# A change to a kernel

A Trainium2 kernel in raw Bass for eight cores. Each change is traced through the code before it is run; then its result is given, and at the end why.

## The inputs

From the reference program:

~~~python
D_MODEL = 1024
BATCH = 8
SEQ = 2048
DEPTH = 1
GRID_W = 64
CTX_LEN = 256
HEAD_DIM = 64
N_HEADS = 16
N_KV_HEADS = 4
GROUP = N_HEADS // N_KV_HEADS
ROPE_AXIS_DIM = HEAD_DIM // 2
ROPE_THETA = 10000.0
Q_BLOCK = 128
N_FGROUPS = 4
FGROUP_DIM = 128
N_BRANCH = 2
Q_W = N_HEADS * HEAD_DIM
KV_W = N_KV_HEADS * HEAD_DIM
F_W = N_FGROUPS * FGROUP_DIM
K_END = Q_W + KV_W
V_END = K_END + KV_W
F_END = V_END + F_W
IN_W = F_END + N_BRANCH * D_MODEL
D_FF = ((8 * D_MODEL // 3 + 255) // 256) * 256
EPS = 1e-6
kernel_name = 'hybrid_gqa_fnet_dit_layer'
def setup_inputs(seed: int = 0) -> dict:
    key = jax.random.key(seed)
    ks = jax.random.split(key, 18)
    def nrm(k, shape, scale):
        return jax.random.normal(k, shape, jnp.float32) * scale
    return {
        'x': nrm(ks[0], (BATCH, SEQ, D_MODEL), 1.0),
        'c': nrm(ks[1], (BATCH, D_MODEL), 1.0),
        'ctx': nrm(ks[2], (BATCH, CTX_LEN, D_MODEL), 1.0),
        'c_ctx': nrm(ks[3], (D_MODEL,), 1.0),
        'w_ada': nrm(ks[4], (DEPTH, D_MODEL, 6 * D_MODEL), 0.5 * D_MODEL ** -0.5),
        'b_ada': nrm(ks[5], (DEPTH, 6 * D_MODEL), 0.01),
        'g_norm_mix': 1.0 + nrm(ks[6], (DEPTH, D_MODEL), 0.1),
        'g_norm_ffn': 1.0 + nrm(ks[7], (DEPTH, D_MODEL), 0.1),
        'w_in': nrm(ks[8], (DEPTH, D_MODEL, IN_W), D_MODEL ** -0.5),
        'b_gate': nrm(ks[9], (DEPTH, N_BRANCH * D_MODEL), 0.1),
        'g_q': 1.0 + nrm(ks[10], (DEPTH, HEAD_DIM), 0.1),
        'g_k': 1.0 + nrm(ks[11], (DEPTH, HEAD_DIM), 0.1),
        'w_attn_proj': nrm(ks[12], (DEPTH, Q_W, D_MODEL), Q_W ** -0.5),
        'w_fourier_proj': nrm(ks[13], (DEPTH, F_W, D_MODEL), F_W ** -0.5),
        'w_o': nrm(ks[14], (DEPTH, D_MODEL, D_MODEL), D_MODEL ** -0.5),
        'w_gate_up': nrm(ks[15], (DEPTH, D_MODEL, 2 * D_FF), D_MODEL ** -0.5),
        'w_down': nrm(ks[16], (DEPTH, D_FF, D_MODEL), D_FF ** -0.5),
        'g_final': 1.0 + nrm(ks[17], (D_MODEL,), 0.1),
    }
~~~

## The kernel

This version passes the check below. Parts that the changes do not touch are left out, as marked.

~~~python
import numpy as np
import ml_dtypes
import concourse.bass as bass
import concourse.mybir as mybir
from concourse.bass_utils import run_bass_kernel_spmd
F32 = mybir.dt.float32
BF16 = mybir.dt.bfloat16
U8 = mybir.dt.uint8
AF = mybir.ActivationFunctionType
ALU = mybir.AluOpType
AX = mybir.AxisListType
D = 1024
S = 2048
CTX = 256
NT = S // 128
NCT = CTX // 128
NKT = NT + NCT
HD = 64
# ... lines 19 to 25 left out
class View:
    __slots__ = ("ap", "sp", "lo", "hi")
    def __init__(self, ap, sp, lo, hi):
        self.ap, self.sp, self.lo, self.hi = ap, sp, lo, hi
class _Node:
    __slots__ = ("id", "eng", "kind", "fn", "cost", "preds", "succs", "npend", "ready", "start", "finish",
                 "pos", "inc", "num", "dma", "nbytes", "is_output", "tk", "prio", "mode")
    def __init__(self, id_, eng, kind, fn, cost):
        self.id, self.eng, self.kind, self.fn, self.cost = id_, eng, kind, fn, cost
# ... lines 35 to 43 left out
        self.nbytes = 0
        self.is_output = False
        self.tk = None
# ... lines 47 to 52 left out
class Tracker:
    ENGS = ("pe", "act", "dve", "pool", "sp")
    LAT = {"pe": 390.0, "act": 190.0, "dve": 190.0, "pool": 300.0, "sp": 100.0}
# ... lines 56 to 68 left out
    def _edges(self, n, reads, writes):
        is_dma = n.kind == "dma"
        for v in reads:
            for r in self.recs[v.sp]:
                if r.lo < v.hi and v.lo < r.hi and (r.kind == "w" or (v.sp == "ps" and r.node.eng != n.eng)):
                    self._edge(r.node, n, is_dma)
        for v in writes:
            for r in self.recs[v.sp]:
# ... lines 77 to 88 left out
    def _record(self, n, reads, writes):
        for v in writes:
            lst = self.recs[v.sp]
            lst[:] = [r for r in lst if not (v.lo <= r.lo and r.hi <= v.hi)]
            lst.append(_Rec(v.lo, v.hi, "w", n))
        for v in reads:
            self.recs[v.sp].append(_Rec(v.lo, v.hi, "r", n))
# ... lines 96 to 112 left out
    def dma(self, qname, pool, out_ap, in_ap, reads=(), writes=(), is_output=False, nbytes=0):
        n = _Node(len(self.nodes), qname, "dma", None, 900.0 if qname == "pool" else 100.0)
        n.dma = (out_ap, in_ap, pool)
        n.nbytes = nbytes
# ... lines 117 to 122 left out
    def schedule(self):
        import heapq
        for n in self.nodes:
            n.npend = len(n.preds)
            for p in n.preds:
                p.succs.append(n)
        free = {e: 0.0 for e in self.ENGS}
        wait_h = {e: [] for e in self.ENGS}
# ... lines 131 to 137 stand in the diff
        remaining = len(self.nodes)
        while remaining:
            best = None
            for e in self.ENGS:
                wh, rh = wait_h[e], run_h[e]
                while wh and wh[0][0] <= free[e]:
                    _, i, nd = heapq.heappop(wh)
                    heapq.heappush(rh, (nd.prio, i, nd))
# ... lines 146 to 153 left out
            st, _, e, from_run = best
            n = None
            if e == "pe":
                top = run_h[e][0][2] if from_run else wait_h[e][0][2]
                if top.prio >= self.LOW:
                    soon = [it for it in wait_h[e][:40] if it[2].prio < self.LOW and it[0] <= st + self.AHEAD_NS]
                    if soon:
# ... lines 161 to 163 left out
                        st, _, n = it
            if n is None:
                if from_run:
                    _, _, n = heapq.heappop(run_h[e])
                else:
                    _, _, n = heapq.heappop(wait_h[e])
            if e == "pe" and n.mode != pe_mode:
                pe_mode = n.mode
                st += self.SWITCH_NS
# ... lines 173 to 181 stand in the diff
            n.pos = len(order[e])
            order[e].append(n)
            remaining -= 1
            for sc in n.succs:
                if n.kind == "dma":
                    lat = 100.0
                elif sc.eng == n.eng:
                    lat = 80.0 if sc.preds[n] else 0.0
# ... lines 190 to 199 left out
    def emit_plan(self):
        plan = {e: [] for e in self.ENGS}
        pools = {p: dict(n=k, vals=[0] * k, last=[None] * k, rr=0) for p, k in self.npools.items()}
        for e in self.ENGS:
            for n in self.order[e]:
                if n.kind == "dma":
# ... lines 206 to 210 left out
                    n.tk = (n.dma[2], si, p["vals"][si], prev)
                    p["last"][si] = n
        out_nodes = []
        for e in self.ENGS:
            seen = {}
            pl = plan[e]
            def wait_on(p):
                if p.kind == "dma":
                    pool, si, val, _ = p.tk
# ... lines 220 to 230 left out
            for n in self.order[e]:
# ... lines 232 to 234 left out
                if n.kind == "dma":
                    prev = n.tk[3]
# ... lines 237 to 242 left out
        for n in out_nodes:
            pool, si, val, _ = n.tk
            if seen.get((pool, si), -1) < val:
                seen[(pool, si)] = val
                plan["sp"].append(("wait_dma", pool, si, val))
# ... lines 248 to 254 left out
    def replay_one(self, nc, name, h, sems, dma_sems):
        for it in self.plan[name]:
# ... lines 257 to 262 left out
            else:
                n = it[1]
                if n.kind == "dma":
                    out_ap, in_ap, pool = n.dma
                    h.dma_start(out=out_ap, in_=in_ap).then_inc(dma_sems[pool][n.tk[1]], 16)
# ... lines 268 to 271 left out
def build(debug=False):
    nc = bass.Bass("TRN2", target_bir_lowering=False)
    K = Tracker()
    K.add_pool("sp", 8)
# ... lines 276 to 282 left out
    badac_d = din("b_ada_col", [128, 48])
    bada_d = din("b_ada", [6 * D])
    gcols_d = din("gcols", [128, 32])
    gq_d = din("g_q", [HD])
    gk_d = din("g_k", [HD])
    gfin_d = din("g_final", [D])
    wq_d = din("w_q", [2, 128, 4096])
    wkv_d = din("w_kv", [128, 4096])
    wf_d = din("w_f", [128, 4096])
# ... lines 292 to 295 left out
    ident_d = din("ident", [128, 128], BF16)
    ropek_d = din("rope_k", [128, NKT * 128])
    ropeq_d = din("rope_q", [4, 128, 512])
    cs_d = din("dft_cs", [128, 256], BF16)
# ... lines 300 to 306 left out
    SB = es.enter_context(nc.sbuf_tensor("SB", [128, SB_BYTES], U8))
    PS = es.enter_context(nc.psum_tensor("PS", [128, 4096], F32))
    sems = {n: es.enter_context(nc.semaphore("s_" + n)) for n in ("pe", "act", "dve", "pool", "sp")}
    dma_sems = {p: [es.enter_context(nc.semaphore("d_%s%d" % (p, i))) for i in range(8)] for p in ("sp", "pool")}
    esz = {F32: 4, BF16: 2, U8: 1}
    KB = 1024
    def sb(off, dt, shape, p0=0, p1=128):
        off = int(off)
        n = int(np.prod(shape))
        nb = n * esz[dt]
        assert off + nb <= SB_BYTES, (off, nb)
        ap = SB[p0:p1, off:off + nb].bitcast(dt)
        if len(shape) == 2:
            ap = ap.rearrange("p (a b) -> p a b", a=shape[0])
        elif len(shape) == 3:
            ap = ap.rearrange("p (a b c) -> p a b c", a=shape[0], b=shape[1])
        elif len(shape) == 4:
            ap = ap.rearrange("p (a b c d) -> p a b c d", a=shape[0], b=shape[1], c=shape[2])
        return View(ap, "sb", off, off + nb)
    def bank(b, nb=1):
        return View(PS[:, b * 512:(b + nb) * 512], "ps", b * 2048, (b + nb) * 2048)
    def bank_bf(b):
        return View(PS[:, b * 512:(b + 1) * 512].bitcast(BF16), "ps", b * 2048, (b + 1) * 2048)
    def sub(v, ap):
        return View(ap, v.sp, v.lo, v.hi)
    def rng(v, ap, elo, ehi, es_):
        return View(ap, v.sp, v.lo + elo * es_, v.lo + ehi * es_)
# ... lines 334 to 352 left out
    def mm(out, lhsT, rhs, start, stop):
        return K.op("pe", lambda h: h.matmul(out.ap, lhsT=lhsT.ap, rhs=rhs.ap, start=start, stop=stop),
                    reads=[lhsT, rhs], writes=[out], cost=max(30.0, 2.0 + 0.418 * fsz(rhs)))
    def mms(parts, mode=0, cost=None):
        def fn(h):
            for o_, l_, r_, st_, sp_ in parts:
                ins = h.matmul(o_.ap, lhsT=l_.ap, rhs=r_.ap, start=st_, stop=sp_)
            return ins
        if cost is None:
            cost = sum(max(30.0, 2.0 + 0.418 * fsz(p[2])) for p in parts)
        reads, seen = [], set()
        for p in parts:
            for v in (p[1], p[2]):
                if (v.sp, v.lo, v.hi) not in seen:
                    seen.add((v.sp, v.lo, v.hi))
                    reads.append(v)
        writes, seen = [], set()
        for p in parts:
            if (p[0].lo, p[0].hi) not in seen:
                seen.add((p[0].lo, p[0].hi))
                writes.append(p[0])
        return K.op("pe", fn, reads=reads, writes=writes, cost=cost, mode=mode)
    def half(b, h):
        lo = b * 2048
        return View(PS[h * 64:(h + 1) * 64, b * 512:(b + 1) * 512], "ps", lo, lo + 2048)
    def group(b, nk, lhs, rhs, more=False):
        for k in range(nk):
            mm(bank(b), lhs(k), rhs(k), k == 0, k == nk - 1 and not more)
    def trs(pairs, ident):
        def fn(h):
            for o_, i_ in pairs:
                ins = h.transpose(out=o_.ap, in_=i_.ap, identity=ident.ap)
            return ins
        return K.op("pe", fn, reads=[p[1] for p in pairs] + [ident], writes=[p[0] for p in pairs], cost=64.0 * len(pairs))
    def act(out, in_, func, scale=1.0, bias=None, accum=None, late=0):
        reads = flat([in_])
        kw = {}
        if isinstance(scale, View):
            reads.append(scale)
            kw["scale"] = scale.ap
        else:
            kw["scale"] = float(scale)
        if isinstance(bias, View):
            reads.append(bias)
            kw["bias"] = bias.ap
        elif bias is not None:
            kw["bias"] = float(bias)
        writes = [out]
        if accum is not None:
            writes.append(accum)
            kw["accum_out"] = accum.ap
        return K.op("act", lambda h: h.activation(out=out.ap, in_=in_.ap, func=func, **kw),
                    reads=reads, writes=writes, cost=ecost("act", in_), late=late)
    def tt(eng, out, a, b, op, per=1.04, late=0):
        return K.op(eng, lambda h: h.tensor_tensor(out=out.ap, in0=a.ap, in1=b.ap, op=op),
                    reads=[a, b], writes=[out], cost=(1600.0 if op == ALU.pow else ecost(eng, out, per)), late=late)
    def ts(eng, out, a, s1, op0, s2=None, op1=None, per=0.55, late=0):
        reads = [a]
        a1 = s1.ap if isinstance(s1, View) else float(s1)
        if isinstance(s1, View):
            reads.append(s1)
        a2 = None
        if s2 is not None:
            a2 = s2.ap if isinstance(s2, View) else float(s2)
            if isinstance(s2, View):
                reads.append(s2)
        if op1 is None:
            return K.op(eng, lambda h: h.tensor_scalar(out=out.ap, in0=a.ap, scalar1=a1, scalar2=None, op0=op0),
                        reads=reads, writes=[out], cost=ecost(eng, out, per), late=late)
        return K.op(eng, lambda h: h.tensor_scalar(out=out.ap, in0=a.ap, scalar1=a1, scalar2=a2, op0=op0, op1=op1),
                    reads=reads, writes=[out], cost=ecost(eng, out, per), late=late)
    def stt(eng, out, a, s, b, op0, op1, late=0):
        reads = [a, b]
        sa = s.ap if isinstance(s, View) else float(s)
        if isinstance(s, View):
            reads.append(s)
        return K.op(eng, lambda h: h.scalar_tensor_tensor(out=out.ap, in0=a.ap, scalar=sa, in1=b.ap, op0=op0, op1=op1),
                    reads=reads, writes=[out], cost=ecost(eng, out), late=late)
    def cp(eng, out, in_, outs=None, late=0):
        w = outs if outs is not None else [out]
        if eng == "act":
            return K.op("act", lambda h: h.copy(out=out.ap, in_=in_.ap), reads=[in_], writes=w, cost=ecost("act", in_), late=late)
        return K.op(eng, lambda h: h.tensor_copy(out=out.ap, in_=in_.ap), reads=[in_], writes=w, cost=ecost(eng, out), late=late)
# ... lines 436 to 439 left out
    def reduce_sum(out, in_):
        return K.op("dve", lambda h: h.tensor_reduce(out=out.ap, in_=in_.ap, axis=AX.X, op=ALU.add),
                    reads=[in_], writes=[out], cost=ecost("dve", in_))
    def load(dst, src_ap, q="sp", after=()):
        return K.dma(q, q, dst.ap, src_ap, reads=list(after), writes=[dst], nbytes=(dst.hi - dst.lo) * 128)
    def spill(dst, src):
        return K.dma("sp", "sp", dst.ap, src.ap, reads=[src], writes=[dst], nbytes=(src.hi - src.lo) * 128)
    def refill(dst, src):
        return K.dma("sp", "sp", dst.ap, src.ap, reads=[src], writes=[dst], nbytes=(dst.hi - dst.lo) * 128)
    def loadw(dst, src_ap, after=()):
        return K.dma("pool", "pool", dst.ap, src_ap, reads=list(after), writes=[dst], nbytes=fsz(dst) * 128 * 4)
    def store(dst_ap, src, is_output=True):
        return K.dma("sp", "sp", dst_ap, src.ap, reads=[src], is_output=is_output, nbytes=(src.hi - src.lo) * 128)
    c_o = 0
    ident = sb(c_o, BF16, (128,)); c_o += 256
    cond = sb(c_o, F32, (8, 2)); c_o += 64
    scond = sb(c_o, BF16, (8, 2)); c_o += 32
    badac = sb(c_o, F32, (48,)); c_o += 192
    gcols = sb(c_o, F32, (32,)); c_o += 128
    modraw = sb(c_o, F32, (4, 8, 2)); c_o += 256
    modc = sb(c_o, F32, (6, 8)); c_o += 192
# ... lines 461 to 463 left out
    gq_bc = sb(c_o, F32, (64,)); c_o += 256
    gk_bc = sb(c_o, F32, (64,)); c_o += 256
    cs_t = sb(c_o, BF16, (256,)); c_o += 512
    fx_t = sb(c_o, BF16, (4, 1)); c_o += 32
    ones = sb(c_o, BF16, (2, 128)); c_o += 512
    scond_bc = sb(c_o, BF16, (8, 128)); c_o += 2048
# ... lines 470 to 472 left out
    hT = sb(13.5 * KB, BF16, (4, 8, 512))
    qT = sb(45.5 * KB, BF16, (4, 8, 512))
    kT = sb(77.5 * KB, BF16, (2, NKT * 128))
    V = sb(86.5 * KB, BF16, (NKT, 256))
    NPT = 6
    PTs = [sb((95.5 + 2 * i) * KB, BF16, (1024,)) for i in range(NPT)]
    NSUM = 7
    sums = [sb((107.5 + 2 * i) * KB, BF16, (1024,)) for i in range(NSUM)]
    ptmp = sb(121.5 * KB, BF16, (1024,))
    ptmp_f = sb(121.5 * KB, F32, (512,))
    xs = sb(123.5 * KB, F32, (512,))
    rd = sb(125.5 * KB, F32, (512,))
    attnTs = [sb((127.5 + 8 * i) * KB, BF16, (8, 512)) for i in range(4)]
# ... lines 486 to 503 stand in the diff
    memset("dve", ones, 0.0)
# ... lines 505 to 515 stand in the diff
    def ada_load(s_, v, hf):
        loadw(s_, wada_d[v * 2 + hf].rearrange("p (k n) -> p k n", k=8))
    def ada_cols(s_, vi, hf, b):
        v = (0, 1, 3, 4)[vi]
        pc = bank(b)
        for cc in range(4):
            mms([(sub(pc, pc.ap[:, cc * 2:cc * 2 + 2]), sub(s_, s_.ap[:, k, cc * 128:(cc + 1) * 128]),
                  sub(scond, scond.ap[:, k, :]), k == 0, k == 7) for k in range(8)], cost=8 * 62.0)
        c0 = v * 8 + hf * 4
        tt("dve", rng(modraw, modraw.ap[:, vi, hf * 4:hf * 4 + 4, :], vi * 16 + hf * 8, vi * 16 + hf * 8 + 8, 4),
# ... lines 526 to 570 stand in the diff
        act(dst, dst, AF.Exp, scale=-0.5)
    def rstd(dst, ms, n=1):
        ts("pool", dst, ms, EPS, ALU.add)
        tt("pool", dst, dst, sub(mhalf, mhalf.ap[:, 0:n]), ALU.pow)
    def hsl(t, k):
        if t >= NT:
            o = (t - NT) * 128
            return rng(hcT, hcT.ap[:, k, o:o + 128], k * 256 + o, k * 256 + o + 128, 2)
        o = (t // 4) * 4096 + k * 512 + (t % 4) * 128
        return rng(hT, hT.ap[:, t // 4, k, (t % 4) * 128:(t % 4) * 128 + 128], o, o + 128, 2)
    def hchunk(tb, k):
        o = tb * 4096 + k * 512
        return rng(hT, hT.ap[:, tb, k, :], o, o + 512, 2)
    bank_i = [0]
    bank_set = [list(range(8))]
    def next_bank():
        b = bank_set[0][bank_i[0] % len(bank_set[0])]
# ... lines 588 to 614 stand in the diff
                m = 2
            ts("dve", v, v, rng(modc, modc.ap[:, m, k:k + 1], m * 8 + k, m * 8 + k + 1, 4), ALU.mult,
               rng(modc, modc.ap[:, m + 1, k:k + 1], m * 8 + 8 + k, m * 8 + 9 + k, 4), ALU.add, per=0.27)
# ... lines 618 to 655 stand in the diff
        cp("act", sub(qT, qT.ap[:, qb, hf * 4:hf * 4 + 4, tl * 128:(tl + 1) * 128]),
           sub(pk, pk.ap[:, 0:512].rearrange("p (c t) -> p c t", c=4)),
           outs=[rng(qT, qT.ap, o, o + 128, 2) for o in (qb * 4096 + (hf * 4 + c) * 512 + tl * 128 for c in range(4))])
    slot_i = [0]
    def wslot(shape):
        s_ = sb(slot_o[slot_i[0] % 2], BF16, shape)
        slot_i[0] += 1
        return s_
    groups = []
    def add_group(minqb, atoms, fn, need, *key):
        groups.append((minqb, atoms, fn, need) + key)
    fb = sb(143.5 * KB, F32, (2048,))
    eo = sb(135.5 * KB, F32, (2, 1024))
    FA = sb(159.5 * KB, BF16, (4, 4, 512))
    G = View(qT.ap[:, 0:2, :, :].rearrange("p q c t -> p (q c t)").rearrange("p (a b c d) -> p a b c d", a=4, b=4, c=4), "sb", qT.lo, qT.lo + 16 * KB)
    Wfs = {}
    def rev(v, lo, n):
# ... lines 673 to 679 stand in the diff
        b = next_bank()
        group(b, 8, lambda k: sub(w, w.ap[:, k, fg * 128:fg * 128 + 128]), lambda k: hchunk(tb, k))
        t0 = tb * 512
        cp("act" if tb % 2 else "dve", rng(fb, fb.ap[:, t0:t0 + 512], t0, t0 + 512, 4), bank(b))
        if tb < 3:
            return
        ev = sub(eo, eo.ap[:, 0, :])
        od = sub(eo, eo.ap[:, 1, :])
        L = 40
        tt("dve", sub(ev, ev.ap[:, 1:1024]), sub(fb, fb.ap[:, 1:1024]), rev(fb, 2047, 1023), ALU.add, late=L)
        tt("dve", sub(od, od.ap[:, 1:1024]), sub(fb, fb.ap[:, 1:1024]), rev(fb, 2047, 1023), ALU.subtract, late=L)
        far = lambda a: rng(FA, FA.ap[:, fg, a, :], (fg * 4 + a) * 512, (fg * 4 + a + 1) * 512, 2)
        f0, f1 = sub(fb, fb.ap[:, 0:1]), sub(fb, fb.ap[:, 1024:1025])
        tt("dve", sub(far(0), FA.ap[:, fg, 0, 0:1]), f0, f1, ALU.add, late=L)
        tt("dve", sub(far(1), FA.ap[:, fg, 1, 0:1]), f0, f1, ALU.subtract, late=L)
        tt("dve", sub(far(0), FA.ap[:, fg, 0, 1:512]), sub(ev, ev.ap[:, 1:512]), rev(ev, 1023, 511), ALU.add, late=L)
        tt("dve", sub(far(1), FA.ap[:, fg, 1, 1:512]), sub(ev, ev.ap[:, 1:512]), rev(ev, 1023, 511), ALU.subtract, late=L)
        tt("dve", sub(far(2), FA.ap[:, fg, 2, 1:512]), sub(od, od.ap[:, 1:512]), rev(od, 1023, 511), ALU.subtract, late=L)
        tt("dve", sub(far(3), FA.ap[:, fg, 3, 1:512]), sub(od, od.ap[:, 1:512]), rev(od, 1023, 511), ALU.add, late=L)
        cp("dve", sub(far(3), FA.ap[:, fg, 3, 0:1]), sub(od, od.ap[:, 512:513]), late=L)
        memset("dve", sub(far(2), FA.ap[:, fg, 2, 0:1]), 0.0)
        cp("dve", rng(fx_t, fx_t.ap[:, fg, :], fg, fg + 1, 2), sub(ev, ev.ap[:, 512:513]), late=L)
    DF = {}
    def dft_load():
        tabs = []
        for i in range(2):
            s_ = sb((175.5 + 8 * i) * KB, BF16, (2, 4, 512))
            tabs.append(s_)
            for j in range(2):
                load(rng(s_, s_.ap[:, j, :, :], j * 2048, j * 2048 + 2048, 2), dftl_d[i * 2 + j].rearrange("p (a b) -> p a b", a=4))
        t1 = tabs[1].lo
        DF["tab"] = lambda a, lt: rng(tabs[a // 2], tabs[a // 2].ap[:, a % 2, lt, :], (a % 2) * 2048 + lt * 512,
# ... lines 712 to 715 left out
        load(DF["alt"], alt_d)
        load(DF["altc"], altc_d)
    def dft_ch(fg):
        for a in range(4):
            pg = bank(next_bank())
            cs_a = sub(cs_t, cs_t.ap[:, (a // 2) * 128:(a // 2) * 128 + 128])
            mms([(sub(pg, pg.ap[:, lt * 128:(lt + 1) * 128]),
                  rng(FA, FA.ap[:, fg, a, lt * 128:(lt + 1) * 128], (fg * 4 + a) * 512, (fg * 4 + a + 1) * 512, 2),
                  cs_a, True, True) for lt in range(4)])
            cp("act" if a % 2 else "dve", rng(G, G.ap[:, fg, a, :, :].rearrange("p a c -> p (a c)"),
                                              (fg * 4 + a) * 512, (fg * 4 + a + 1) * 512, 2), pg)
        pgx = bank(next_bank())
        GX = DF["GX"]
        mm(sub(pgx, pgx.ap[0:1, 0:128]), rng(fx_t, fx_t.ap[:, fg, :], fg, fg + 1, 2), sub(cs_t, cs_t.ap[:, 0:128]), True, True)
        cp("dve", rng(GX, GX.ap[:, fg, :], fg * 128, fg * 128 + 128, 2), sub(pgx, pgx.ap[0:1, 0:128]))
    def dft_pos(fg):
        ga = lambda a, lt: rng(G, G.ap[:, fg, a, lt, :], (fg * 4 + a) * 512, (fg * 4 + a + 1) * 512, 2)
        tab, alt, altc, GX = DF["tab"], DF["alt"], DF["altc"], DF["GX"]
# ... lines 734 to 737 left out
        for h in range(2):
            qh = dtmp[h]
            b = next_bank()
            group(b, 4, lambda k: ga(2 + h, k), lambda k: tab(2 + h, k))
            cp("act", qh, bank(b))
            b = next_bank()
            group(b, 4, lambda k: ga(h, k), lambda k: tab(h, k), more=h == 0)
            if h == 0:
                mm(bank(b), gx, alt, False, True)
            pp = bank(b)
            tt("dve", sub(yv, y2[:, 0:512, h]), pp, qh, ALU.subtract)
            if h == 0:
                tt("dve", sub(yv, yrev(2046, 511)), sub(pp, pp.ap[:, 1:512]), sub(qh, qh.ap[:, 1:512]), ALU.add)
            else:
                tt("dve", sub(yv, yrev(2047, 512)), pp, qh, ALU.add)
        px = bank(next_bank())
        mms([(sub(px, px.ap[:, 0:1]), ga(0, lt), sub(altc, altc.ap[:, 0:1]), lt == 0, False) for lt in range(4)]
            + [(sub(px, px.ap[:, 0:1]), gx, sub(alt, alt.ap[:, 0:1]), False, True)])
        cp("dve", sub(yv, YT.ap[:, fg, 1024:1025]), sub(px, px.ap[:, 0:1]))
# ... lines 757 to 766 left out
    def mix_load(jp):
        s_ = wslot((28, 256))
        loadw(s_, wmix_d[jp].rearrange("p (k n) -> p k n", k=28))
        Wm[wm_n[0] % 4] = s_
# ... lines 771 to 777 left out
    def mix_group(tb, j, part, ld=True):
# ... lines 779 to 783 left out
        b = next_bank()
# ... lines 785 to 788 left out
        if part in (0, 2):
            group(b, 8, lhs, lambda k: hchunk(tb, k))
            jb = j + (8 if part == 2 else 0)
            act(tF if part else tA, bank(b), AF.Tanh, scale=0.5, bias=rng(bgate, bgate.ap[:, jb:jb + 1], jb, jb + 1, 4))
        elif part == 1:
            group(b, 8, lhs, lambda k: at_v(tb, k))
            stt("dve", tA, tA, 1.0, bank(b), ALU.add, ALU.mult)
        else:
            group(b, 4, lhs, lambda k: yt_v(k, tb))
            stt("dve", tF, tF, 1.0, bank(b), ALU.add, ALU.mult)
            tt("dve", mt_v(tb, j), tA, tF, ALU.add, late=10)
# ... lines 800 to 810 left out
    def ada_late_cols(vi, hf):
        s_ = ada_next()
        ada_cols(s_, vi, hf, next_bank())
        if (vi, hf) == (3, 1):
            stt("dve", mcol(4), sub(modraw, modraw.ap[:, 3, :, 0]), 1.0, gffn, ALU.add, ALU.mult)
            cp("dve", mcol(5), sub(modraw, modraw.ap[:, 2, :, 0]))
    def ada_late_rows(gt, v, hf):
        g_half = rng(gt, gt.ap[:, hf * 512:(hf + 1) * 512], hf * 512, hf * 512 + 512, 4)
        load(g_half, bada_d[v * 1024 + hf * 512:v * 1024 + hf * 512 + 512].partition_broadcast(128))
        s_ = ada_next()
        pb = bank(next_bank())
        for k in range(8):
            mm(pb, sub(scond_bc, scond_bc.ap[:, k, :]), sub(s_, s_.ap[:, k, :]), k == 0, k == 7)
        tt("dve", g_half, pb, g_half, ALU.add)
        if v == 2:
            ts("dve", g_half, g_half, 0.5, ALU.mult)
    def Q_groups(qb):
        for hf in range(2):
            for tl in range(4):
                if qb == 2:
                    add_group(1, 10, late_ada.pop(0), 286)
                    add_group(1, 0, ada_prefetch, 286)
                add_group(max(qb - 1, 0), 9, lambda t=qb * 4 + tl, hf=hf: Qhalf(t, hf), 144 * qb - 2)
# ... lines 834 to 841 left out
    add_group(1, 0, lambda: load_tabq(2), N0)
    add_group(1, 0, ada_prefetch, N0)
    Q_groups(2)
    add_group(2, 0, lambda: load_tabq(3), N1)
# ... lines 846 to 858 left out
    def emit_group():
        _, atoms, fn = groups.pop(0)[:3]
# ... lines 861 to 873 left out
    steps = [(qb, c, kt) for qb, c in units for kt in range(NKT)]
    def s_bank(n):
        return bank((n % 2) * 2, 2)
    def qk(n):
# ... lines 878 to 881 left out
        for kc in range(2):
            for h in range(2):
                o = p * NKT * 128 + kt * 128 + kc * 64
                l_ = rng(kT, kT.ap[h * 64:(h + 1) * 64, p, kt * 128 + kc * 64:kt * 128 + kc * 64 + 64], o, o + 64, 2)
                r_ = rng(qT, qT.ap[h * 64:(h + 1) * 64, qb, c, :], qb * 4096 + c * 512, qb * 4096 + c * 512 + 512, 2)
                lo = (b0 + h) * 2048
                o_ = View(PS[kc * 64:kc * 64 + 64, (b0 + h) * 512:(b0 + h + 1) * 512], "ps", lo, lo + 2048)
                parts.append((o_, l_, r_, True, True))
        mms(parts, mode=1, cost=216.0)
    def av(n):
# ... lines 892 to 895 left out
        for r in range(2):
            for h in range(2):
                hd = 2 * p + h
                l_ = rng(V, V.ap[r * 64:(r + 1) * 64, kt, hd * 64:hd * 64 + 64], kt * 256, kt * 256 + 256, 2)
                parts.append((half(4 + r, h), l_, sub(pt, pt.ap[r * 64:(r + 1) * 64, h * 512:(h + 1) * 512]),
                              kt == 0, kt == NKT - 1))
        mms(parts, mode=1, cost=216.0)
    sum_i = [0]
    cur = {}
    def pair_add(n):
# ... lines 906 to 910 left out
        if i % 2 == 0:
# ... lines 912 to 914 left out
            tt("dve", slot, a, b, ALU.add, per=0.52)
        else:
            slot = cur["sums"][-1]
            tt("dve", ptmp, a, b, ALU.add, per=0.52)
            tt("dve", slot, slot, ptmp, ALU.add, per=0.52)
    def finish_unit(qb, c):
        cp("dve", xs, bank(4), late=-30)
        tt("dve", xs, xs, bank(5), ALU.add, late=-30)
        ss = cur["sums"]
        b = next_bank()
        K.level = 1
        for i, s_ in enumerate(ss):
            for h in range(2):
                mm(bank(b), sub(ones, ones.ap[:, h, :]), sub(s_, s_.ap[:, h * 512:(h + 1) * 512]),
                   i == 0 and h == 0, i == len(ss) - 1 and h == 1)
        K.level = 0
        cp("dve", rd, bank(b))
# ... lines 932 to 936 left out
        tt("dve", rng(at, at.ap[:, c, :], c * 512, c * 512 + 512, 2), xs, rd, ALU.mult, late=L)
        credit[0] -= 10
    def step(n):
        qb, c, kt = steps[n]
        pt = PTs[n % NPT]
        act(pt, s_bank(n), AF.Exp)
        if n + 2 < len(steps):
            qk(n + 2)
        if kt % 2 == 1:
            av(n - 1)
# ... lines 947 to 967 stand in the diff
    for n in range(len(steps)):
        qb, c, kt = steps[n]
        drain(n)
        step(n)
        if kt == NKT - 1:
            finish_unit(qb, c)
        give(qb, RATE)
    K.level = 3
    bank_set[0] = list(range(8))
    rest = [g[4] for g in groups if len(g) > 4]
    while rest and rest[0][2]:
        mix_group(*rest.pop(0), False)
# ... lines 980 to 989 left out
    for idx, jp in enumerate(seq):
# ... lines 991 to 993 left out
        if idx == 1:
            loadw(Wo, wo_d.rearrange("p (k n) -> p k n", k=8), after=[mt_v(3, 2 * seq[0] + 1)])
        if idx == 2:
            for t in range(4):
                load(xb4[t], x_d[t * 128:(t + 1) * 128, :], after=[mt_v(3, 2 * seq[1] + 1)])
# ... lines 999 to 1003 left out
    while groups:
        groups.pop(0)[2]()
# ... lines 1006 to 1014 left out
    def load_pair(pr, after=()):
        sl = wgu_slots[pr % 2]
        loadw(sl, wgu_d[pr].rearrange("p (k a n) -> p k a n", k=8, a=2), after=after)
    def E1a(t):
        xb = xb4[t % 4]
        if t >= 4:
            load(xb, x_d[t * 128:(t + 1) * 128, :])
        tb, tl = t // 4, t % 4
        m = MTs[tb]
        for nb in range(2):
            po = bank(next_bank())
            for j in range(8):
                mm(po, rng(m, m.ap[:, j, tl * 128:(tl + 1) * 128], j * 512 + tl * 128, j * 512 + tl * 128 + 128, 2),
                   rng(Wo, Wo.ap[:, j, nb * 512:(nb + 1) * 512], j * 1024 + nb * 512, j * 1024 + nb * 512 + 512, 2), j == 0, j == 7)
            tmh = rng(tmpf, tmpf.ap[:, nb * 512:(nb + 1) * 512], nb * 512, nb * 512 + 512, 4)
            tt("dve", tmh, po, rng(GTm, GTm.ap[:, nb * 512:(nb + 1) * 512], nb * 512, nb * 512 + 512, 4), ALU.mult)
            xh = rng(xb, xb.ap[:, nb * 512:(nb + 1) * 512], nb * 512, nb * 512 + 512, 4)
            tt("dve", xh, tmh, xh, ALU.add)
        spill(x1_dv(t), xb)
        c0 = 64 + (t % 4) * 2
        act(junke, xb, AF.Square, scale=1.0 / 32.0, accum=st_v(c0))
        rstd(st_v(c0 + 1), st_v(c0))
        xn = xne[t % 2]
        act(xn, xb, AF.Copy, scale=st_v(c0 + 1))
    def E1b(t):
        tb, tl = t // 4, t % 4
        m = MTs[tb]
        xn = xne[t % 2]
        pT = bank_bf(next_bank())
        trs([(sub(pT, pT.ap[:, k * 128:(k + 1) * 128]), sub(xn, xn.ap[:, k * 128:(k + 1) * 128])) for k in range(8)], ident)
        hv = lambda k: rng(m, m.ap[:, k, tl * 128:(tl + 1) * 128], k * 512 + tl * 128, k * 512 + tl * 128 + 128, 2)
        cp("act", sub(m, m.ap[:, :, tl * 128:(tl + 1) * 128]), sub(pT, pT.ap.rearrange("p (k t) -> p k t", k=8)),
           outs=[hv(k) for k in range(8)])
        for k in range(8):
            ts("dve", hv(k), hv(k), rng(modc, modc.ap[:, 4, k:k + 1], 32 + k, 33 + k, 4), ALU.mult,
               rng(modc, modc.ap[:, 5, k:k + 1], 40 + k, 41 + k, 4), ALU.add, per=0.27)
    for t in range(NT + 1):
        if t < NT:
# ... lines 1053 to 1055 left out
        if t in (4, 8):
            load_pair(t // 4 - 1, after=[mt_v(0, 0) if t == 4 else mt_v(1, 0)])
    gfin = sb(GTm.lo, F32, (1024,))
    junk2 = sb(scond_bc.lo, BF16, (1024,))
    load(gfin, gfin_d.partition_broadcast(128))
    wdn_v = wdn_d.rearrange("p (k n) -> p k n", k=NFF)
    def load_wd(c, after):
        if c < 2:
            w = Wds[0]
            loadw(rng(w, w.ap[:, c * 8:(c + 1) * 8, :], c * 8192, (c + 1) * 8192, 2), wdn_v[:, c * 8:(c + 1) * 8, :], after=after)
        else:
            loadw(Wds[1], wdn_v[:, 16:22, :], after=after)
# ... lines 1068 to 1070 left out
    def act_i(i, c0, c1):
        return rng(acts[i], acts[i].ap[:, c0:c1], c0, c1, 2)
    for pr in range(NFF // 2):
        sl = wgu_slots[pr % 2]
        for a in range(2):
            i = pr * 2 + a
            for tq in range(4):
                pg_, pu_ = bank(next_bank()), bank(next_bank())
                rhs4 = lambda k: mt_v(tq, k)
                for k in range(8):
                    mm(pg_, sub(sl, sl.ap[:, k, 0, a * 128:a * 128 + 128]), rhs4(k), k == 0, k == 7)
                for k in range(8):
                    mm(pu_, sub(sl, sl.ap[:, k, 1, a * 128:a * 128 + 128]), rhs4(k), k == 0, k == 7)
                sgi = sg[tq % 2]
                act(sgi, pg_, AF.Silu)
                tt("dve", act_i(i, tq * 512, tq * 512 + 512), pu_, sgi, ALU.mult)
# ... lines 1087 to 1092 left out
    for t in range(NT):
        x1t = x1b[t % 4]
        refill(x1t, x1_dv(t))
        for nb in range(2):
            pd = bank(next_bank())
            for ii in range(NFF):
                mm(pd, act_i(ii, t * 128, (t + 1) * 128),
                   wd_v(ii, nb), ii == 0, ii == NFF - 1)
            tmh = tm2[(t * 2 + nb) % 4]
            tt("dve", tmh, pd, rng(GTf, GTf.ap[:, nb * 512:(nb + 1) * 512], nb * 512, nb * 512 + 512, 4), ALU.mult)
            x1h = rng(x1t, x1t.ap[:, nb * 512:(nb + 1) * 512], nb * 512, nb * 512 + 512, 4)
            tt("dve", x1h, tmh, x1h, ALU.add)
        c0 = 80 + (t % 4) * 2
        act(junk2, x1t, AF.Square, scale=1.0 / 32.0, accum=st_v(c0))
# ... lines 1107 to 1111 left out
    with nc.Block() as block:
# ... lines 1113 to 1125 left out
        def _(h):
            K.replay_one(nc, "sp", h, sems, dma_sems)
# ... lines 1128 to 1130 left out
def _consts():
# ... lines 1132 to 1142 left out
    rope = np.zeros((NKT, 128, 2, 64), np.float32)
# ... lines 1144 to 1164 left out
def _prep(inputs):
    f = lambda a: np.ascontiguousarray(np.asarray(a, dtype=np.float32))
    cst = _consts()
    pk = lambda w: np.ascontiguousarray(w.reshape(-1, 128, w.shape[1]).transpose(1, 0, 2)).reshape(128, -1)
# ... lines 1169 to 1219 left out
~~~

## The check

Each version is built for the chip and then run in the instruction-level simulator with its race detector on. The run must end, and the outputs must be finite and agree with the reference within bounds. A version can fail by a data race, a semaphore race, a deadlock, NaN or inf, wrong values, a read of memory that it has not written, or a refusal by the build. The simulator fills memory that was never written with NaN and refuses most reads of bytes that still belong to an earlier tile. The race detector takes semaphore waits and drains, with what follows from them, as order. Queue order serves between TensorE's matmuls and transposes, except in the row-tile case below; on another engine it does not order a compute instruction's write after an earlier compute instruction's read, whatever the distance. It also counts as data races, when nothing orders them, two engines on one PSUM bank and 32-partition quadrant, reads included; two matmuls from different row tiles of one tiling mode into one bank and quadrant; and two Pool instructions in which different Q7 cores both read or both write the same 16 partitions, the cores being counted from each operand's start partition. A wait on an engine's compute instruction covers its earlier compute instructions. Most reads of SBUF or PSUM bytes last written under another tensor's name are refused, padding included.

## Change 1, to the kernel above

~~~diff
--- before.py
+++ after.py
@@ -131,7 +131,8 @@
         run_h = {e: [] for e in self.ENGS}
         order = {e: [] for e in self.ENGS}
         pe_mode = 0
-        dma_free = 0.0
+        dma_free = {"sp": 0.0, "pool": 0.0}
+        rate = {"sp": 150.0, "pool": 220.0}
         for n in self.nodes:
             if n.npend == 0:
                 heapq.heappush(wait_h[n.eng], (0.0, n.id, n))
@@ -173,9 +174,9 @@
             n.start = st
             free[e] = st + n.cost
             if n.kind == "dma":
-                t_begin = max(st + 1500.0, dma_free)
-                t_end = t_begin + n.nbytes / 220.0
-                dma_free = t_end
+                t_begin = max(st + 1500.0, dma_free[e])
+                t_end = t_begin + n.nbytes / rate[e]
+                dma_free[e] = t_end
                 n.finish = t_end + 800.0
             else:
                 n.finish = st + n.cost
@@ -486,18 +487,13 @@
     YT = sb(159.5 * KB, BF16, (4, 2048))
     slot_o = [175.5 * KB, 189.5 * KB]
     dtmp = [sb((203.5 + 2 * i) * KB, F32, (512,)) for i in range(2)]
-    qsq = [sb(151.5 * KB, F32, (512,))]
-    qu = [sb(153.5 * KB, F32, (512,))]
-    qw = [sb(155.5 * KB, F32, (512,))]
-    qr = [sb(157.5 * KB, BF16, (512,))]
+    qsq = [sb(o * KB, F32, (512,)) for o in (151.5, 143.5)]
+    qu = [sb(o * KB, F32, (512,)) for o in (153.5, 145.5)]
+    qw = [sb(o * KB, F32, (512,)) for o in (155.5, 147.5)]
+    qr = [sb(o * KB, BF16, (512,)) for o in (157.5, 149.5)]
+    XN_DVE, EV_DVE = 12, 0
     tabqs = [sb((199.5 + 2 * i) * KB, F32, (4, 2, 64)) for i in range(2)]
     load(cond, cond_d.rearrange("p (a b) -> p a b", a=8))
-    load(badac, badac_d)
-    load(gcols, gcols_d)
-    load(ident, ident_d)
-    load(gq_bc, gq_d.partition_broadcast(128))
-    load(gk_bc, gk_d.partition_broadcast(128))
-    load(cs_t, cs_d)
     memset("dve", mhalf, -0.5)
     memset("dve", eps_t, EPS)
     eps_col = sub(eps_t, eps_t.ap[:, 0:1])
@@ -505,11 +501,9 @@
     for h in range(2):
         memset("dve", sub(ones, ones.ap[:, h, h * 64:h * 64 + 64]), 1.0)
     act(scond, cond, AF.Silu)
-    cp("dve", scond_bc, sub(scond, scond.ap[:, :, 0:1].to_broadcast([128, 8, 128])))
     gmix = sub(gcols, gcols.ap[:, 0:8])
     gffn = sub(gcols, gcols.ap[:, 8:16])
     bgate = sub(gcols, gcols.ap[:, 16:32])
-    ts("dve", bgate, bgate, 0.5, ALU.mult)
     ada_slots = [sb(o * KB, BF16, (8, 512)) for o in (127.5, 135.5, 143.5, 151.5)]
     Wkv = sb(159.5 * KB, BF16, (8, 512))
     Wq = [sb((175.5 + 8 * i) * KB, BF16, (8, 512)) for i in range(2)]
@@ -526,45 +520,48 @@
            sub(pc, pc.ap[:, 0:8].rearrange("p (c n) -> p c n", c=4)),
            sub(badac, badac.ap[:, c0:c0 + 4].unsqueeze(2).to_broadcast([128, 4, 2])), ALU.add)
     mcol = lambda i: rng(modc, modc.ap[:, i, :], i * 8, i * 8 + 8, 4)
-    xr = [sb(o * KB, F32, (1024,)) for o in (95.5, 99.5, 103.5, 107.5, 127.5, 131.5)]
+    xr = [sb((53.5 + 4 * i) * KB, F32, (1024,)) for i in range(6)] + [sb((95.5 + 4 * i) * KB, F32, (1024,)) for i in range(4)]
     xnb = [sb((111.5 + 2 * i) * KB, BF16, (1024,)) for i in range(2)]
     junk = sb(115.5 * KB, BF16, (1024,))
     tabk = sb(117.5 * KB, F32, (NKT, 2, 64))
-    hcT = sb(136 * KB, BF16, (8, 256))
-    ksq = [sb((142 + 3.5 * i) * KB, F32, (256,)) for i in range(2)]
-    ku = [sb((143 + 3.5 * i) * KB, F32, (256,)) for i in range(2)]
-    kw_ = [sb((144 + 3.5 * i) * KB, F32, (256,)) for i in range(2)]
-    kr = [sb((145 + 3.5 * i) * KB, BF16, (256,)) for i in range(2)]
+    hcT = sb(167.5 * KB, BF16, (8, 256))
+    ksq = [sb((127.5 + 7 * i) * KB, F32, (512,)) for i in range(2)]
+    ku = [sb((129.5 + 7 * i) * KB, F32, (512,)) for i in range(2)]
+    kw_ = [sb((131.5 + 7 * i) * KB, F32, (512,)) for i in range(2)]
+    kr = [sb((133.5 + 7 * i) * KB, BF16, (512,)) for i in range(2)]
     def xsrc(t):
         return x_d[t * 128:(t + 1) * 128, :] if t < NT else ctx_d[(t - NT) * 128:(t - NT + 1) * 128, :]
     def xload(t):
-        load(xr[t % 6], xsrc(t), after=[modc] if t >= 4 else [])
-    for t in range(4):
+        load(xr[t % 10], xsrc(t))
+    xload(0)
+    xload(1)
+    load(ident, ident_d)
+    load(badac, badac_d)
+    load(gcols, gcols_d)
+    xload(2)
+    xload(3)
+    load(gk_bc, gk_d.partition_broadcast(128))
+    for t in range(4, 6):
         xload(t)
+    load(tabk, ropek_d.rearrange("p (a b c) -> p a b c", a=NKT, b=2))
+    for t in range(6, 10):
+        xload(t)
+    load(gq_bc, gq_d.partition_broadcast(128))
+    load(cs_t, cs_d)
     ada_seq = ((1, 0), (1, 1), (0, 0), (0, 1))
     for i in range(4):
         ada_load(ada_slots[i], (0, 1)[ada_seq[i][0]], ada_seq[i][1])
     loadw(Wkv, wkv_d.rearrange("p (k n) -> p k n", k=8))
-    for i in range(4):
-        ada_cols(ada_slots[i], ada_seq[i][0], ada_seq[i][1], 4 + i % 2)
-    load(tabk, ropek_d.rearrange("p (a b c) -> p a b c", a=NKT, b=2))
-    for j, (raw, i) in enumerate(((1, 0), (1, 1))):
-        stt("dve", mcol(2 * j), sub(modraw, modraw.ap[:, 1, :, j]), 1.0, gmix, ALU.add, ALU.mult)
-        cp("dve", mcol(2 * j + 1), sub(modraw, modraw.ap[:, 0, :, j]))
-    for t in range(4, 6):
-        xload(t)
-    for i in range(2):
-        loadw(Wq[i], wq_d[i].rearrange("p (k n) -> p k n", k=8), after=[modc])
+    ts("dve", bgate, bgate, 0.5, ALU.mult)
     gk_b = sub(gk_bc, gk_bc.ap.unsqueeze(1).to_broadcast([128, NKT * 2, 64]))
     tabk3 = sub(tabk, tabk.ap.rearrange("p a b c -> p (a b) c"))
     tt("dve", tabk3, tabk3, gk_b, ALU.mult)
+    cp("dve", scond_bc, sub(scond, scond.ap[:, :, 0:1].to_broadcast([128, 8, 128])))
     def load_tabq(qb):
         tq = tabqs[qb % 2]
         load(tq, ropeq_d[qb].rearrange("p (a b c) -> p a b c", a=4, b=2))
         t3 = sub(tq, tq.ap.rearrange("p a b c -> p (a b) c"))
         stt("dve", t3, t3, 0.125, sub(gq_bc, gq_bc.ap.unsqueeze(1).to_broadcast([128, 8, 64])), ALU.mult, ALU.mult)
-    load_tabq(0)
-    load_tabq(1)
     st_v = lambda a, n=1: rng(stats, stats.ap[:, a:a + n], a, a + n, 4)
     def rstd_act(dst, ms, n=1):
         act(dst, ms, AF.Ln, bias=eps_col)
@@ -588,27 +585,33 @@
         bank_i[0] += 1
         return b
     def P1(t):
-        xb = xr[t % 6]
-        if t >= 6:
-            xload(t)
-        c0 = (t % 4) * 2
-        act(junk, xb, AF.Square, scale=1.0 / 32.0, accum=st_v(c0))
-        rstd_act(st_v(c0 + 1), st_v(c0))
-        xn = xnb[t % 2]
-        act(xn, xb, AF.Copy, scale=st_v(c0 + 1))
-        pT = bank_bf(next_bank())
-        trs([(sub(pT, pT.ap[:, k * 128:(k + 1) * 128]), sub(xn, xn.ap[:, k * 128:(k + 1) * 128])) for k in range(8)], ident)
-        outs = [hsl(t, k) for k in range(8)]
-        if t < NT:
-            dst = sub(hT, hT.ap[:, t // 4, :, (t % 4) * 128:(t % 4) * 128 + 128])
-        else:
-            dst = sub(hcT, hcT.ap[:, :, (t - NT) * 128:(t - NT + 1) * 128])
-        cp("act", dst, sub(pT, pT.ap.rearrange("p (k t) -> p k t", k=8)), outs=outs)
+        c0 = 96 + ((t // 2) % 4) * 4
+        for i in range(2):
+            if t + i >= 10:
+                xload(t + i)
+        for i in range(2):
+            act(junk, xr[(t + i) % 10], AF.Square, scale=1.0 / 32.0, accum=st_v(c0 + i))
+        rstd_act(st_v(c0 + 2, 2), st_v(c0, 2), 2)
+        for i in range(2):
+            xb, xn = xr[(t + i) % 10], xnb[i]
+            if t + i < XN_DVE:
+                ts("dve", xn, xb, st_v(c0 + 2 + i), ALU.mult)
+            else:
+                act(xn, xb, AF.Copy, scale=st_v(c0 + 2 + i))
+            pT = bank_bf(next_bank())
+            trs([(sub(pT, pT.ap[:, k * 128:(k + 1) * 128]), sub(xn, xn.ap[:, k * 128:(k + 1) * 128])) for k in range(8)], ident)
+            outs = [hsl(t + i, k) for k in range(8)]
+            tl = (t + i) % 4
+            if t < NT:
+                dst = sub(hT, hT.ap[:, t // 4, :, tl * 128:tl * 128 + 128])
+            else:
+                dst = sub(hcT, hcT.ap[:, :, tl * 128:(tl + 1) * 128])
+            cp("act" if t + i >= EV_DVE else "dve", dst, sub(pT, pT.ap.rearrange("p (k t) -> p k t", k=8)), outs=outs)
     def MOD(t):
         for k in range(8):
             if t < NT:
-                o = (t // 4) * 4096 + k * 512 + (t % 4) * 128
-                v = rng(hT, hT.ap[:, t // 4, k, (t % 4) * 128:(t % 4) * 128 + 256], o, o + 256, 2)
+                o = (t // 4) * 4096 + k * 512
+                v = rng(hT, hT.ap[:, t // 4, k, :], o, o + 512, 2)
                 m = 0
             else:
                 v = rng(hcT, hcT.ap[:, k, :], k * 256, k * 256 + 256, 2)
@@ -618,38 +621,46 @@
     def swapped(v, nh):
         a = v.ap
         return sub(v, bass.AP(a.tensor, a[:, 32:33].offset, [list(a.ap[0]), [64, nh], [-32, 2], [1, 32]]))
-    def rope(pv, nh, sq, u, w, outb, tab, tabv, ss, rs):
-        h3 = lambda v: sub(v, v.ap.rearrange("p (h d) -> p h d", h=nh))
-        h4 = lambda v: sub(v, v.ap.rearrange("p (h a d) -> p h a d", h=nh, a=2))
+    def rope(pv, sq, u, w, outb, tab, tabv, ss, rs, split):
+        h3 = lambda v: sub(v, v.ap.rearrange("p (h d) -> p h d", h=8))
+        h4 = lambda v: sub(v, v.ap.rearrange("p (h a d) -> p h a d", h=8, a=2))
+        if split:
+            hs = lambda v: sub(v, v.ap.rearrange("p (t h d) -> p t h d", t=2, h=4))
+            tb_ = lambda a: sub(tabv, tab(a).unsqueeze(2).to_broadcast([128, 2, 4, 64]))
+        else:
+            hs = h3
+            tb_ = lambda a: sub(tabv, tab(a).unsqueeze(1).to_broadcast([128, 8, 64]))
         act(sq, pv, AF.Square, scale=0.125)
-        tt("dve", h3(u), h3(pv), sub(tabv, tab(0).unsqueeze(1).to_broadcast([128, nh, 64])), ALU.mult)
-        tt("dve", h3(w), h3(pv), sub(tabv, tab(1).unsqueeze(1).to_broadcast([128, nh, 64])), ALU.mult)
+        tt("dve", hs(u), hs(pv), tb_(0), ALU.mult)
+        tt("dve", hs(w), hs(pv), tb_(1), ALU.mult)
         reduce_sum(ss, h3(sq))
-        rstd_act(rs, ss, nh)
-        tt("dve", h4(u), h4(u), swapped(w, nh), ALU.add)
-        tt("dve", h3(outb), h3(u), sub(rs, rs.ap.unsqueeze(2).to_broadcast([128, nh, 64])), ALU.mult)
+        rstd_act(rs, ss, 8)
+        tt("dve", h4(u), h4(u), swapped(w, 8), ALU.add)
+        tt("dve", h3(outb), h3(u), sub(rs, rs.ap.unsqueeze(2).to_broadcast([128, 8, 64])), ALU.mult)
     def KV(t):
-        pkv = bank(next_bank())
-        for k in range(8):
-            mm(pkv, hsl(t, k), sub(Wkv, Wkv.ap[:, k, :]), k == 0, k == 7)
-        i = t % 2
-        tk = rng(tabk, tabk.ap[:, t, :, :], t * 128, t * 128 + 128, 4)
-        rope(sub(pkv, pkv.ap[:, 0:256]), 4, ksq[i], ku[i], kw_[i], kr[i], lambda a: tk.ap[:, a, :], tk,
-             st_v(8 + i * 8, 4), st_v(12 + i * 8, 4))
-        cp("act", rng(V, V.ap[:, t, :], t * 256, t * 256 + 256, 2), sub(pkv, pkv.ap[:, 256:512]))
+        bk, bv = next_bank(), next_bank()
+        for i in range(2):
+            for kv, b in enumerate((bk, bv)):
+                o_ = sub(bank(b), PS[:, b * 512 + i * 256:b * 512 + i * 256 + 256])
+                mms([(o_, hsl(t + i, k), sub(Wkv, Wkv.ap[:, k, kv * 256:kv * 256 + 256]), k == 0, k == 7) for k in range(8)])
+        j = (t // 2) % 2
+        tk = rng(tabk, tabk.ap[:, t:t + 2, :, :], t * 128, t * 128 + 256, 4)
+        rope(bank(bk), ksq[j], ku[j], kw_[j], kr[j], lambda a: tk.ap[:, :, a, :], tk, st_v(112 + j * 16, 8), st_v(120 + j * 16, 8), True)
+        cp("act", rng(V, V.ap[:, t:t + 2, :], t * 256, t * 256 + 512, 2), sub(bank(bv), bank(bv).ap.rearrange("p (t n) -> p t n", t=2)))
         pk = bank_bf(next_bank())
-        trs([(sub(pk, pk.ap[:, p * 128:(p + 1) * 128]), sub(kr[i], kr[i].ap[:, p * 128:(p + 1) * 128])) for p in range(2)], ident)
-        cp("dve", sub(kT, kT.ap[:, :, t * 128:(t + 1) * 128]), sub(pk, pk.ap[:, 0:256].rearrange("p (a t) -> p a t", a=2)),
-           outs=[rng(kT, kT.ap, p * NKT * 128 + t * 128, p * NKT * 128 + t * 128 + 128, 2) for p in range(2)])
+        trs([(sub(pk, pk.ap[:, p * 256 + i * 128:p * 256 + i * 128 + 128]),
+              sub(kr[j], kr[j].ap[:, i * 256 + p * 128:i * 256 + p * 128 + 128])) for i in range(2) for p in range(2)], ident)
+        cp("dve", sub(kT, kT.ap[:, :, t * 128:(t + 2) * 128]), sub(pk, pk.ap[:, 0:512].rearrange("p (a t) -> p a t", a=2)),
+           outs=[rng(kT, kT.ap, p * NKT * 128 + t * 128, p * NKT * 128 + t * 128 + 256, 2) for p in range(2)])
     qi = [0]
     def Qhalf(t, hf):
-        i = 0
+        i = qi[0] % len(qsq)
         qi[0] += 1
         b = next_bank()
         group(b, 8, lambda k: hsl(t, k), lambda k: sub(Wq[hf], Wq[hf].ap[:, k, :]))
         tb_ = tabqs[(t // 4) % 2]
         tq = rng(tb_, tb_.ap[:, t % 4, :, :], (t % 4) * 128, (t % 4) * 128 + 128, 4)
-        rope(bank(b), 8, qsq[i], qu[i], qw[i], qr[i], lambda a: tq.ap[:, a, :], tq, st_v(24 + i * 16, 8), st_v(32 + i * 16, 8))
+        rope(bank(b), qsq[i], qu[i], qw[i], qr[i], lambda a: tq.ap[:, a, :], tq, st_v(24 + i * 16, 8), st_v(32 + i * 16, 8), False)
         pk = bank_bf(next_bank())
         trs([(sub(pk, pk.ap[:, c * 128:(c + 1) * 128]), sub(qr[i], qr[i].ap[:, c * 128:(c + 1) * 128])) for c in range(4)], ident)
         qb, tl = t // 4, t % 4
@@ -673,7 +684,7 @@
         return sub(v, bass.AP(v.ap.tensor, v.ap[:, lo:lo + 1].offset, [list(v.ap.ap[0]), [-1, n]]))
     def load_f():
         s_ = sb(191.5 * KB, BF16, (8, 512))
-        loadw(s_, wf_d.rearrange("p (k n) -> p k n", k=8))
+        loadw(s_, wf_d.rearrange("p (k n) -> p k n", k=8), after=[Wq[1]])
         Wfs["w"] = s_
     def F_blk(fg, tb):
         w = Wfs["w"]
@@ -947,21 +958,26 @@
             av(n)
             pair_add(n)
     RATE = 1.6
-    for t in range(4):
-        P1(t)
-    MOD(0)
-    MOD(2)
-    for t in range(4):
-        KV(t)
-        Qhalf(t, 0)
-    for t in range(4, NKT, 2):
-        P1(t)
-        P1(t + 1)
-        MOD(t)
-        KV(t)
-        KV(t + 1)
+    for t0 in range(0, NKT, 4):
+        P1(t0)
+        if t0 < NT:
+            P1(t0 + 2)
+        MOD(t0)
+        if t0 == 8:
+            load_tabq(0)
+            load_tabq(1)
+            for i in range(2):
+                loadw(Wq[i], wq_d[i].rearrange("p (k n) -> p k n", k=8), after=[xr[1]])
+        KV(t0)
+        if t0 < NT:
+            KV(t0 + 2)
+        if t0 == 12:
+            for t in range(4):
+                Qhalf(t, 0)
     for t in range(4):
         Qhalf(t, 1)
+    for l_ in (qsq, qu, qw, qr):
+        l_.pop()
     qk(0)
     qk(1)
     bank_set[0] = [6, 7]
~~~

### Trace

1. Hunks in order.
 - Scheduler: `dma_free` and `rate` become per-queue estimates; no memory is touched.
 - Q scratch: `qsq`, `qu`, `qw`, `qr` get a second copy at 143.5 to 150.5 KB. Six early loads leave their old place.
 - `scond_bc` and the `bgate` scaling move down.
 - Setup hunk: `xr` grows to ten tiles, `hcT` moves to 167.5 KB and `ksq` to `kr` double in width. Loads are reordered. The `ada_cols` loop, the `stt`/`cp` pair into `mcol(0..3)`, the `Wq` loads and both `load_tabq` calls are taken out.
 - `P1` handles two tiles, `MOD` four, and `KV` two, with its K and V matmuls in two banks. `rope` gains `split`, and `Qhalf` rotates its scratch.
 - `load_f` waits for `Wq[1]` readers.
 - The prologue loop becomes steps of four, with `load_tabq` and the `Wq` loads at `t0 == 8`.

2. Scheduler. `t_begin = max(st + 1500.0, dma_free[e])` is indexed by the node's engine. The `rate` keys are "sp" and "pool", the only queues that the printed `load`, `loadw`, `spill`, `refill` and `store` use. Only predicted times change; the edges come from `_edges`. This closes.

3. Early loads. `ident`, `badac`, `gcols`, `gk_bc`, `gq_bc` and `cs_t` all reappear in the setup hunk. Is `bgate` scaled before its bytes arrive? `load(gcols, gcols_d)` is recorded before `ts("dve", bgate, ...)`. Its view keeps the bounds of `gcols`, so a read-after-write edge exists. `scond_bc` is copied after `act(scond, cond, AF.Silu)`. Both close.

4. Byte layout of the prologue.
 - `xr[0..5]` covers 53.5 to 77.5 KB, inside `qT` blocks 1 to 3. `xr[6..9]` covers 95.5 to 111.5 KB. `xnb` is at 111.5 to 115.5, `junk` 115.5 to 117.5, and `tabk` takes 18*2*64*4 = 9216 bytes, 117.5 to 126.5.
 - `ksq` to `kr` copy 0 is 127.5 to 134.5 KB; copy 1 is 134.5 to 141.5.
 - `Wkv` is 159.5 to 167.5 and `hcT` 167.5 to 171.5; `Wq` starts at 175.5.
 - No two tiles live in the prologue overlap, except that the K scratch and second Q scratch lie over `ada_slots` (127.5 to 159.5). Those loads are recorded first as writes of the slots, so a later scratch write meets a write-after-write record.
 - The prologue `Qhalf` calls take t = 0 to 3 and write only `qT` block 0, 45.5 to 53.5 KB, clear of `xr`.
 The layout closes.

5. `P1` by hand.
 - P1(0): c0 = 96; squares go to stats 96 and 97, `rstd_act` fills 98 and 99, and the scales are read from 98 and 99.
 - P1(2): c0 = 100. P1(10): c0 = 96 + (5 % 4)*4 = 100; tiles 10 and 11 are reloaded into `xr[0]` and `xr[1]`, after the recorded reads of tiles 0 and 1.
 - P1(16): tiles 16 and 17 in `xr[6]` and `xr[7]`, destination `hcT` columns 0 and 128. P1(18) is skipped by `if t0 < NT`.
 The index coverage is 0 to 17. The declaration of `stats` is in lines left out, so whether columns up to 143 fit cannot be summed here.

6. `KV` by hand. KV(0) takes two banks, `bk` and `bv`, for its matmuls. In each, i = 0 writes columns 0 to 255 over eight k with start at k = 0, then i = 1 does the same on 256 to 511. Does the second start destroy the first half? The Trainium skill's PSUM page states that a first matmul clears only the written bits of the bank, not the data. The first group has ended by then, so its sums survive.
 `rope` with `split` reads the bank as 2 x 4 x 64 against `tabk[:, t:t+2, a, :]` broadcast over heads. That is a partition dimension and three free ones. The transposes land at p*256 + i*128, matching the 256-column copy into `kT`. For KV(16), `tabk[:, 16:18]` is the last pair of eighteen. This closes.

7. `Qhalf` scratch. `i = qi[0] % len(qsq)` alternates 0 and 1 in the prologue. After the `pop` calls the length is 1, so the later `Qhalf` closures use 151.5 KB only. `load_tabq(0)` and the `Wq` loads at t0 = 8 precede the first `Qhalf` at t0 = 12. `Wq` is loaded `after=[xr[1]]`, an ordering read of bytes the DMA does not fetch. This closes.

8. `MOD` and its scalars. Its instruction reads `rng(modc, modc.ap[:, m, k:k + 1], ...)` and `modc.ap[:, m + 1, k:k + 1]`, with m = 0 for t below 16 and m = 2 for the context. Who writes `modc` rows 0 to 3? The removed lines did: `stt("dve", mcol(2 * j), ...)` and `cp("dve", mcol(2 * j + 1), ...)`.
 No added line carries them. The setup hunk adds only loads, the `bgate` scaling and the `scond_bc` copy, and the last hunk calls only `P1`, `MOD`, `load_tabq`, `loadw`, `KV` and `Qhalf`.

9. Could another writer remain? The printed survivors are in `ada_late_cols`: `stt("dve", mcol(4), ...)` and `cp("dve", mcol(5), ...)`, rows 4 and 5 only. They run from the groups of `Q_groups(2)`, after the prologue.
 Could a hidden line write them? The old setup hunk covers lines 526 to 570 and the new one 520 to 567; the next starts at 588 and 585. The offset is 3 at both ends, and lines 571 to 587 are printed and hold no write of `modc`. Left-out text is unchanged, and the old early writers were exactly the deleted lines. The `ada_cols` calls that filled `modraw` 0 and 1 are gone too, so the four loaded `ada_slots` have no consumer.

10. First trip. P1(0) and P1(2) fill `hT` tiles 0 to 3. MOD(0), k = 0, reads `modc[:, 0, 0:1]` and `modc[:, 1, 0:1]`. `_edges` finds no write record over those bytes, so no wait is made and none would help. `modc` has its own 192 bytes in the constants area, with no load into it. The scalars are bytes never written, which the simulator fills with NaN; multiplying `hT` by them would give NaN in every K, V and Q.

11. Weighing. Steps 2 to 7 close, apart from the unseen width of `stats`. Step 10 fails on every schedule and is met at the first `MOD`, before any output. The cause is an operand whose producers were deleted. It should be reported as a read of unwritten memory; the alternative label is the NaN that the fill produces on the same instruction.

Verdict before the run: it reads memory that it has not written, or goes out of bounds (chance of passing: 3 in 100).

### Result

The version read memory that it had not written, or went out of bounds.

~~~text
RuntimeError: Attempt to read data for sbuf tensor SB (id: 6) accessed memory that's uninitialized
~~~

## Trying a fix

Steps 8 to 10 found it: the uninitialized bytes of tensor SB (id 6) are very probably the `modc` scalars that `MOD(0)` reads. The repair must restore both deleted stages, `ada_cols` into `modraw`, then `mcol(0..3)`, recorded before K scratch overwrites `ada_slots` and before `MOD`.

~~~diff
--- before.py
+++ after.py
@@ -553,4 +553,9 @@
         ada_load(ada_slots[i], (0, 1)[ada_seq[i][0]], ada_seq[i][1])
     loadw(Wkv, wkv_d.rearrange("p (k n) -> p k n", k=8))
+    for i in range(4):
+        ada_cols(ada_slots[i], ada_seq[i][0], ada_seq[i][1], 4 + i % 2)
+    for j in range(2):
+        stt("dve", mcol(2 * j), sub(modraw, modraw.ap[:, 1, :, j]), 1.0, gmix, ALU.add, ALU.mult)
+        cp("dve", mcol(2 * j + 1), sub(modraw, modraw.ap[:, 0, :, j]))
     ts("dve", bgate, bgate, 0.5, ALU.mult)
     gk_b = sub(gk_bc, gk_bc.ap.unsqueeze(1).to_broadcast([128, NKT * 2, 64]))
~~~

All four `mcol` rows gain writers recorded after the loads of `badac`, `gcols` and the four slots, and before every `MOD`. Banks 4 and 5 return to the rotation through tracked edges, and no bytes are added. The remaining risk is a second fault behind the first: `stats` must reach column 143, and the doubled scratch is untested past the first `MOD`. The build accepted those slices, so passing is likely. Chance of passing: 88 in 100.

The patched version passed the check.

The run confirms that restoring both deleted stages ends the fault and that nothing hidden behind it fails the check; the patched version was not run on a chip. The patch cures the fault: it supplies the missing operands and gives up no part of the change. The restored loop names banks 4 and 5, as it did before the change. "Banks 4 and 5 return to the rotation" is false: `bank_set` lists all eight, so they had never left it.

## Why change 1 failed

The rule is that most reads of bytes that nothing has written are refused, as this one was; it comes from the message and the stated check. `_edges` orders an instruction only against recorded accesses, so a missing writer yields no wait, and no wait could supply a value. Before the change, the `ada_cols` loop and the `stt`/`cp` pair, recorded ahead of the prologue, supplied the scalars.

On a chip, not run, `hT` and `hcT` would be scaled and shifted by whatever SBUF held: the code alone shows harm.

The trace in hindsight. Steps 8 to 10 decided it.

Step 2 is false in "Only predicted times change": `schedule` picks instructions from heaps keyed by predicted times, so the order on an engine may change as well; the edges do not.

Step 4 is false in that its exception names only "the K scratch and second Q scratch": the first Q scratch, 151.5 to 158.5 KB, also lies over the last of `ada_slots`; recorded writes order it as well.

Step 1 is false in "`load_f` waits for `Wq[1]` readers": for an SBUF read `_edges` looks only at records of kind "w", so `after=[Wq[1]]` waits for writes of `Wq[1]`, not for its readers.

Step 9's inference over left-out lines is borne out by the patched version, which puts those writers back and passes. The width of `stats`, left open in step 5, is settled by the same run, since the patched version keeps those columns.

To carry over. When a change moves or deletes a setup block, list each tile the block wrote and find, for every remaining read, a write recorded before it; a tracker that builds waits from recorded writes stays silent when the writer is gone.
